# A change to a kernel

A Trainium2 kernel in raw Bass. Each change is traced through the code before it is run; then its result is given, and at the end why.

## The inputs

From the reference program:

~~~python
D_MODEL = 2048
BATCH = 1
SEQ = 256
DEPTH = 1
CHUNK = 64
N_MIXERS = 4
CONV_KERNEL = 31
LN_EPS = 1e-5
RWKV_HEAD_DIM = 64
RWKV_HEADS = D_MODEL // RWKV_HEAD_DIM
DECAY_LORA = 96
AAA_LORA = 96
GATE_LORA = 256
GN_EPS = 64e-5
SHORT_KERNEL = 3
FOX_HEAD_DIM = 128
FOX_HEADS = D_MODEL // FOX_HEAD_DIM
Q_BLOCK = 128
D_FF = 4 * D_MODEL
RMS_EPS = 1e-6
D_MIX = D_MODEL
D_POOL = D_MIX // 2
POOL_WINDOWS = (2, 4, 8, 16)
N_POOL_GROUPS = len(POOL_WINDOWS)
POOL_GROUP = D_POOL // N_POOL_GROUPS
D_ATTN = D_MIX - D_POOL
N_HEADS = 8
HEAD_DIM = D_ATTN // N_HEADS
IDX_HEADS = 16
IDX_DIM = 64
INDEXER_SCALE = (IDX_HEADS * IDX_DIM) ** -0.5
MAX_TOPK = 256
N_BUCKETS = 32
MAX_DISTANCE = 128
PEER_HEADS = 8
PEER_KEYS = 128
N_EXPERTS = PEER_KEYS * PEER_KEYS
PEER_QDIM = 256
PEER_HALF = PEER_QDIM // 2
PEER_TOPK = 16
PEER_CHUNK = 128
ALPHA = (2 * DEPTH) ** 0.25
BETA = (8 * DEPTH) ** -0.25
NEG_INF = -1e30
D_IN = sum(SPLIT_SIZES)
_drawn_inputs = setup_inputs
def setup_inputs(seed=0):
    out = dict(first_inputs(seed))
    for name, value in second_inputs(seed + 1).items():
        if name != "x":
            out[name + "_2"] = value
    return out
def setup_inputs(seed=0):
    import zlib
    import numpy as np
    out = dict(_drawn_inputs(seed))
    spreads = {}
    factors = {'norm1_g': 3.041,
     'cc_b_in': 3.117,
     'cc_ln_g': 2.944,
     'cc_ln_b': 3.298,
     'ln2_b_2': 2.79,
     'norm2_g': 3.358,
     'cc_dw_b': 3.354,
     'cc_b_out': 3.996}
    for name, (base, spread) in spreads.items():
        noise = np.random.default_rng([zlib.crc32(name.encode()), seed]).standard_normal(out[name].shape)
        drawn = base * np.exp(spread * noise) if base else spread * noise
        out[name] = __import__('jax').numpy.asarray(drawn.astype(out[name].dtype))
    for name, factor in factors.items():
        out[name] = (out[name] * factor).astype(out[name].dtype)
    return out
~~~

## The kernel

This version passes the check below. Parts that the changes do not touch are left out, as marked.

~~~python
from contextlib import ExitStack
import concourse.bass as bass
from concourse import mybir
F32 = mybir.dt.float32
F32R = mybir.dt.float32r
U32 = mybir.dt.uint32
ACT = mybir.ActivationFunctionType
ALU = mybir.AluOpType
AX = mybir.AxisListType.X
P = 128
TOK = 256
NT = TOK // P
D = 2048
KT = D // P
D_FF = 4 * D
TAPS = 31
PAD = TAPS - 1
PE_TAPS, LAST_TAPS = 2, 11
CONV_STEPS = 2 * (TAPS - PE_TAPS + 1)
LAST_STEPS = 2 * (TAPS - LAST_TAPS + 1)
LN_EPS, RMS_EPS = 1e-5, 1e-6
# ... lines 22 to 34 left out
SLOTS = PEER_HEADS * PEER_TOPK
RING = 8
DENSE = 1472
CUTS = (0, 512, 1024, DENSE)
# ... lines 39 to 42 left out
G_IN, G_OUT, G_MLP, G_PROJ, G_MIX, G_QRY, G_END = 0, 8, 12, 44, 54, 58, 62
SUBS = 8
# ... lines 45 to 47 left out
PROJ_ORDER = (8, 9, 0, 1, 4, 5, 2, 3, 6, 7)
def build(nc, a, out):
    with ExitStack() as ctx:
        def sem(name):
            return ctx.enter_context(nc.semaphore(name))
        def at(name, offset, shape, dtype=F32):
            return nc.alloc_sbuf_tensor_at(name, [shape[0], *shape[1:]], dtype, offset=offset)
        KB = 1024
        base = (nc.sbuf_base + 63) // 64 * 64
        o_x, o_t, o_ah, o_al = base, base + 16 * KB, base + 32 * KB, base + 48 * KB
        o_raw, o_hi, o_lo = base + 64 * KB, base + 96 * KB, base + 112 * KB
        o_z = base + 128 * KB
        o_c = o_z + 64 * KB
        X = at("X", o_x, [P, KT, TOK])
        T = at("T", o_t, [P, KT, TOK])
        fold = T[:, KT - 4:KT]
        A = at("A", o_ah, [P, 2, KT, TOK], F32R)
        assert o_al == o_ah + KT * TOK * 4
# ... lines 66 to 70 left out
        o = o_c + C_END * 4
        VT = at("VT", o, [P, V_END]); o += V_END * 4
        dwT = at("dwT", o, [P, KT, 32]); o += KT * 32 * 4
        mean_sb = at("mean_sb", o, [P, TOK]); o += TOK * 4
# ... lines 75 to 90 stand in the diff
        B_hi, B_lo = B[:, 0], B[:, 1]
        upad = at("upad", o_z + 48 * KB, [P, 2, PAD + TOK])
        sig = at("sig", o_z + 51 * KB, [P, 2, TOK])
        diag = at("diag", o_z + 53 * KB, [P, 2, LAST_TAPS, P])
# ... lines 95 to 100 left out
        wt = at("wt", o_z + 48 * KB, [P, KT, 144])
# ... lines 102 to 152 left out
        rows = at("rows", o_raw, [P, RING, D])
# ... lines 154 to 167 left out
        gb = at("gb", base, [P, 2, D])
        y = at("y", base + 16 * KB, [P, NT, D])
        mixed = at("mixed", base + 32 * KB, [P, NT, D])
        def psum(name):
# ... lines 172 to 177 stand in the diff
        raw_in = sems(*[f"raw_in{c}" for c in range(4)])
        hi_done, lo_done = sems("hi_done", "lo_done")
        sub_used = sem("sub_used")
        bank_done = sems(*[f"bank_done{m}" for m in range(4)])
        bank_free = sems(*[f"bank_free{m}" for m in range(4)])
        passed = sem("passed")
        consts_in, cst2_in, rows_in = sems("consts_in", "cst2_in", "rows_in")
        part_in = sems(*[f"part_in{c}" for c in range(4)])
        xsq_ok, xsc_ok = sems("xsq_ok", "xsc_ok")
        xadd_ok, ssq_ok, sum_ok, proj_ok = sems("xadd_ok", "ssq_ok", "sum_ok", "proj_ok")
        vt_ps, vt_ok, x_ps, x_ok = sems("vt_ps", "vt_ok", "x_ps", "x_ok")
        rbB_ok, brow_ps, brow_ok, brow_out = sems("rbB_ok", "brow_ps", "brow_ok", "brow_out")
        conv_step, dve_step, diag_ok, taps_ps = sems("conv_step", "dve_step", "diag_ok", "taps_ps")
        rsq_ok, hidh_ok, hid_ok = sems("rsq_ok", "hidh_ok", "hid_ok")
        NORMS = ("rms1", "lnc", "rms2", "rms3", "ln1")
        n_mean, n_meansb, n_cent, n_sq, n_var, n_eps, n_root, n_out, n_hi, n_op = (
# ... lines 194 to 200 stand in the diff
        idx_ps, idx_rel, idx_acc = sems("idx_ps", "idx_rel", "idx_acc")
        v_ps, v_ok, lg_ps, lg_ok, cen_ok, exp_ok, prob_ok = sems(
            "v_ps", "v_ok", "lg_ps", "lg_ok", "cen_ok", "exp_ok", "prob_ok")
        pT_ps, pT_ok, att_ps, att_hi, att_lo = sems("pT_ps", "pT_ok", "att_ps", "att_hi", "att_lo")
        subk_in, subT_ps, subT_ok, hn_ps, hn_ok = sems("subk_in", "subT_ps", "subT_ok", "hn_ps", "hn_ok")
        key_ps, key_ok, gcen_ok, gexp_ok, eid_ok = sems(
            "key_ps", "key_ok", "gcen_ok", "gexp_ok", "eid_ok")
        row_in = sems(*[f"row_in{j}" for j in range(RING)])
        row_used, ering_ok, dots_ok, gelu_ok, coef_ok = sems("row_used", "ering_ok", "dots_ok", "gelu_ok", "coef_ok")
        keyT_ps, keyT_ok, coefT_ps, coefT_ok, oh_ok, quad_ps, mat_ok = sems(
            "keyT_ps", "keyT_ok", "coefT_ps", "coefT_ok", "oh_ok", "quad_ps", "mat_ok")
        key_neg_ok = sem("key_neg_ok")
        vhi_ok, vlo_ok, ghi_ok, glo_ok, piece_used, vring_ok = sems(
            "vhi_ok", "vlo_ok", "ghi_ok", "glo_ok", "piece_used", "vring_ok")
        alpha_ps, rest_ok, mixed_ok = sems("alpha_ps", "rest_ok", "mixed_ok")
        gb_in, var_ok, rt_ok, y_ok, y_out = sems("gb_in", "var_ok", "rt_ok", "y_ok", "y_out")
# ... lines 217 to 238 left out
        def _(sp):
# ... lines 240 to 244 left out
            def chunk(c, view, g, G):
                sp.wait_ge(lo_done, G * SUBS + (2 * c + 2 - SUBS))
# ... lines 247 to 249 left out
            for c in range(4):
                cols = slice(c * D // 4, (c + 1) * D // 4)
                sp.dma_start(xnat[:, :, cols], a["x"][0].rearrange("(t p) d -> p t d", p=P)[:, :, cols]
                             ).then_inc(part_in[c], 16)
# ... lines 254 to 256 left out
            with sp.Fori(1, G_OUT) as g:
                for c in range(4):
                    sp.wait_ge(lo_done, g * SUBS + (2 * c + 2 - SUBS))
# ... lines 260 to 276 left out
            def value_rows(i, slot):
                sp.dma_start(v_raw[:, slot], w_v[bass.ds(i, 1)].rearrange("o p n -> (o p) n")
                             ).then_inc(part_in[slot], 16)
# ... lines 280 to 287 left out
            for i, name in enumerate(("ln2_g", "ln2_b")):
                sp.dma_start(gb[:, i, :], a[name].broadcast_to([P, D])).then_inc(gb_in, 16)
            for t in range(NT):
                for half in range(2):
                    cols = slice(half * D // 2, (half + 1) * D // 2)
                    sp.wait_ge(y_ok, 2 * t + half + 1)
                    sp.dma_start(out[0, t * P:(t + 1) * P, cols], y[:, t, cols]).then_inc(y_out, 16)
            sp.wait_ge(y_out, 2 * 16 * NT)
        @block.gpsimd
        def _(pool):
            with pool.Fori(0, G_END) as G:
                for s in range(SUBS):
                    pool.wait_ge(hi_done, G * SUBS + (s + 1))
                    nc.gpsimd.tensor_tensor(w_lo[:, s % 4], raw[:, s // 2, 2 * (s % 2):2 * (s % 2) + 2, :],
                                            w_hi[:, s % 4].bitcast(F32), ALU.subtract).then_inc(lo_done, 1)
            def gather(table, t, first, n):
                with pool.Fori(0, n // (2 * RING)) as r:
                    for half in range(2):
# ... lines 306 to 308 left out
                        pool.wait_ge(ering_ok, 2 * r + (half + 1 + first // RING))
                        for j in range(RING):
                            pool.wait_ge(row_used, (2 * r + half) * RING + (first + j + 1))
# ... lines 312 to 339 left out
            half = SLOTS // RING
# ... lines 341 to 345 left out
        def _(pe):
            def group(hi, lo, G, ready, base, step, order, hooks, both=None):
                for s in range(SUBS):
# ... lines 349 to 351 left out
                    pe.wait_ge(lo_done, G * SUBS + (s + 1))
                    for m in range(4):
                        if s == 0:
                            pe.wait_ge(bank_free[m], G + 1)
                        for k in range(2):
                            wh = w_hi[:, s % 4, k, order[m] * P:(order[m] + 1) * P]
                            wl = w_lo[:, s % 4, k, order[m] * P:(order[m] + 1) * P]
                            dst, kt = bank[m][:, 0:TOK], 2 * s + k
# ... lines 360 to 368 left out
                        if s == SUBS - 1:
                            last.then_inc(bank_done[m], 1)
                    if s < SUBS - 1:
# ... lines 372 to 377 left out
            def column_means(dst, src, ready, done):
                for k in range(KT):
                    ready(k)
                    last = nc.tensor.matmul(dst[:, 0:TOK], ones, src[:, k, :], start=(k == 0), stop=(k == KT - 1))
                last.then_inc(done, 1)
            def mean_of_sum(ready, value, done):
                pe.wait_ge(ready, value)
                nc.tensor.matmul(misc[0][:, 0:TOK], ones, tile_sum[:], start=True, stop=True).then_inc(done, 1)
            for m in range(4):
                pe.sem_inc(bank_free[m], 1)
            pe.wait_ge(consts_in, 16 * 12)
            nc.tensor.transpose(bank[0][:, 0:P], vrow[:, 0, :], ident)
            nc.tensor.transpose(bank[0][:, P:V_END], vrow[0:V_END - P, 1, :], ident[0:V_END - P, 0:V_END - P]
# ... lines 391 to 417 stand in the diff
                if h >= 4:
                    pe.wait_ge(brow_ok, h - 3)
                nc.tensor.matmul(misc[h % 4][:, 0:384], rbB[:, h, :], cst[0:BUCKETS, C_HOT:C_HOT + 384],
                                 start=True, stop=True).then_inc(brow_ps, 1)
            def taps(g, n=PE_TAPS):
                pe.wait_ge(brow_ok, HEADS)
                pe.wait_ge(diag_ok, g * (2 * PE_TAPS) + 2 * n)
                for i in range(2):
# ... lines 426 to 430 left out
                    last.then_inc(taps_ps, 1)
            with pe.Fori(1, 8) as g:
                group(A_hi, A_lo, g, n_op["rms1"], 0, 1, swap, {1: lambda: taps(g - 1)})
            taps(7, LAST_TAPS)
            pe.wait_ge(bank_free[0], 9)
            column_means(bank[0], Z, lambda k: pe.wait_ge(conv_step, CONV_STEPS * (k // 2 + 1) if k < 14 else 7 * CONV_STEPS + LAST_STEPS),
                         n_mean["lnc"])
            column_means(misc[1], T, lambda k: pe.wait_ge(n_sq["lnc"], k // 4 + 1), n_var["lnc"])
            groups(B_hi, B_lo, G_OUT, 4, n_op["lnc"], both=B)
# ... lines 440 to 447 left out
            def index_scores(b, heads):
                nk = P * (b + 1)
                per = 512 // nk
# ... lines 451 to 461 left out
            pe.wait_ge(n_out["rms3"], 2 * KT)
# ... lines 463 to 492 left out
            def logits(b, at_bank):
                nk = P * (b + 1)
                per = 512 // nk
# ... lines 496 to 546 left out
            pe.wait_ge(sum_ok, KT)
            nc.tensor.matmul(misc[0][:, 0:TOK], ones, mix_sum[:], start=True, stop=True).then_inc(n_mean["ln1"], 1)
            column_means(misc[1], T, lambda k: pe.wait_ge(n_sq["ln1"], k // 4 + 1), n_var["ln1"])
# ... lines 550 to 588 left out
            def turn_weights(t):
# ... lines 590 to 592 left out
                nc.tensor.transpose(misc[2][:, 0:P], coef[:, t, :], ident).then_inc(coefT_ps, 1)
# ... lines 594 to 622 left out
            def value_products(R, final=False):
                for u in range(4):
                    pe.wait_ge(glo_ok, 4 * R + (u + 1))
                    pe.wait_ge(vlo_ok, 4 * R + (u + 1))
                    for c in range(PIECES):
                        cols = slice(CUTS[c], CUTS[c + 1])
                        vh, vl = v_hi[u % 2][:, cols], v_lo[:, u, cols]
                        for t in range(NT):
                            dst = acc[t][c][:, 0:CUTS[c + 1] - CUTS[c]]
                            gh, gl = g_hi[:, u % 2, t, :], g_lo[:, u % 2, t, :]
                            nc.tensor.matmul(dst, gh, vh, start=False, stop=False)
                            nc.tensor.matmul(dst, gh, vl, start=False, stop=False)
                            last = nc.tensor.matmul(dst, gl, vh, start=False, stop=final and u == 3)
# ... lines 636 to 640 left out
        def _(act):
            def round_sub(G, s, raw_count):
                act.wait_ge(raw_in[s // 2], raw_count)
                if s >= 4:
                    act.wait_ge(sub_used, G * 7 + (s - 3))
                elif s == 3:
                    if not (isinstance(G, int) and G == 0):
                        act.wait_ge(bank_done[3], G)
# ... lines 649 to 656 stand in the diff
                if not last:
                    for s in range(3):
                        round_sub(G + 1, s, then)
            def landed(G):
                return (G + 9) * 16
            def squares(n, src):
                for p in range(4):
                    act.wait_ge(n_cent[n], p + 1)
                    nc.scalar.activation(T[:, 4 * p:4 * p + 4, :], src[:, 4 * p:4 * p + 4, :], ACT.Square
                                         ).then_inc(n_sq[n], 1)
            def take_root(n):
                act.wait_ge(n_eps[n], 1)
                nc.scalar.activation(root[:], rstd[:], ACT.Sqrt).then_inc(n_root[n], 1)
            def rms_tiles(n, g, base):
                for m in range(4):
                    k = 4 * g + m
                    act.wait_ge(n_out[n], k + 1)
                    nc.scalar.copy(A_hi[:, k, :], T[:, k, :]).then_inc(n_hi[n], 1)
                    if base + k >= 4:
                        act.wait_ge(ssq_ok, base + k - 3)
                    nc.scalar.activation(xsq[:, m, :], X[:, k, :], ACT.Square).then_inc(n_sq[n], 1)
            VEC = (("norm1_g", V_N1), ("norm2_g", V_N2), ("final_g", V_FIN), ("cc_b_in", V_BV), ("cc_dw_b", V_DWB),
                   ("cc_ln_g", V_LNG), ("cc_ln_b", V_LNB), ("cc_b_out", V_BOUT), ("ln1_g", V_L1G),
                   ("ln1_b", V_L1B), ("pool_scale", V_PSC))
            for name, col in VEC:
                v = a[name].rearrange("(r c) -> r c", c=P) if name == "final_g" else a[name][0].rearrange("(r c) -> r c", c=P)
# ... lines 683 to 703 stand in the diff
                for i in range(2):
                    for j in taps:
# ... lines 706 to 732 stand in the diff
            act.wait_ge(brow_ok, HEADS)
            act.dma_start(scratch.rearrange("(h p x) -> p h x", p=P, x=384), brow[:]).then_inc(brow_out, 16)
# ... lines 735 to 747 stand in the diff
                    nc.scalar.activation(T[:, k, :], Z[:, k, :], ACT.Silu, bias=VT[:, V_LNB + k:V_LNB + k + 1],
# ... lines 749 to 756 stand in the diff
                    act.wait_ge(bank_done[m], G + 1)
                    act.sem_inc(passed, 1)
                    nc.scalar.copy(fold[:, m, :], bank[m][:, TOK:2 * TOK]).then_inc(fold_ok, 1)
# ... lines 760 to 766 stand in the diff
                        nc.scalar.activation(relu[:, m, :], sq[:, m, :], ACT.Relu).then_inc(relu_ok, 1)
                    for m in range(4):
                        act.wait_ge(relu_ok, q * 16 + (4 * g + m + 1))
                        nc.scalar.activation(B_hi[:, 4 * g + m, :], relu[:, m, :], ACT.Square).then_inc(hidh_ok, 1)
                    act.wait_ge(hidh_ok, q * 16 + (4 * g + 4))
            def mlp_out(q):
                with act.Fori(0, 4) as g:
                    G = q * 8 + g + (G_MLP + 4)
                    ahead(G, landed(G), landed(G + 1))
# ... lines 776 to 779 left out
            with act.Fori(1, 3) as q:
                mlp_in(q)
                mlp_out(q)
# ... lines 783 to 790 stand in the diff
                act.wait_ge(n_op["rms3"], KT)
                act.wait_ge(n_mean["rms3"], 1)
                act.wait_ge(brow_out, 16)
# ... lines 794 to 796 left out
            def mixer_tables():
                act.dma_start(poolw[:], a["pool_w"][0].rearrange("g (c p) n -> p g c n", p=P)).then_inc(poolw_in, 16)
                for h in range(HEADS):
                    first = h * P * 384 + P - 1
                    act.dma_start(BT[:, h, :], scratch[first:first + P * 383].rearrange("(p x) -> p x", x=383)[:, 0:TOK]
                                  ).then_inc(BT_in, 16)
            def keys_twice():
                act.wait_ge(wt_in, 64)
                nc.scalar.copy(wt[:, :, 0:64], wt[:, :, 64:128]).then_inc(wt2_ok, 1)
            def tail():
                act.wait_ge(tail_ps, 1)
                act.wait_ge(n_op["rms3"], KT)
                nc.scalar.copy(kidx[:], misc[0][:, 0:TOK]).then_inc(tail_ok, 1)
                nc.scalar.mul(widx[:], misc[1][:, 0:32].rearrange("p (t h) -> p t h", t=NT), IDX_SCALE
                              ).then_inc(tail_ok, 1)
            def index_relu(first):
# ... lines 813 to 826 left out
            def values(i):
                for kb in range(NT):
                    act.wait_ge(v_ps, 2 * i + kb + 1)
                    nc.scalar.copy(vnat[:, kb, 512 * i:512 * i + 512], misc[2 + kb][:]).then_inc(v_ok, 1)
            def turned(b, before):
                for r in range(2 * (b + 1)):
                    act.wait_ge(pT_ps, before + r + 1)
                    nc.scalar.copy(pT[b][:, 4 * r:4 * r + 4, :], misc[r][:].rearrange("p (i q) -> p i q", i=4)
# ... lines 835 to 837 left out
                exponent(0)
            middles = {1: keys_twice, 2: index_relu(0), 4: mixer_tables, 9: values_and_exponent}
            after = {0: small_weights, 1: tail, 2: index_relu(4), 3: index_relu(8), 6: pool_scaled,
# ... lines 841 to 847 stand in the diff
            act.wait_ge(bank_done[3], G_MIX)
            for p in range(2):
                act.wait_ge(pm_ok, 4 * p + 4)
                nc.scalar.copy(A_hi[:, 4 * p:4 * p + 4, :], proj[:, 4 * p:4 * p + 4, :]).then_inc(pm_hi, 1)
            values(1)
            for n, (b, i) in enumerate(((1, 0), (0, 0), (1, 1), (0, 1))):
# ... lines 854 to 859 stand in the diff
            nc.scalar.copy(mean_sb[:], misc[0][:, 0:TOK]).then_inc(n_meansb["ln1"], 1)
            act.dma_start(subk[:], a["peer_subkeys"][0].rearrange("i k d -> k i d")).then_inc(subk_in, 16)
            squares("ln1", X)
            take_root("ln1")
            for p in range(4):
                act.wait_ge(n_out["ln1"], 4 * (p + 1))
                nc.scalar.copy(A_hi[:, 4 * p:4 * p + 4, :], X[:, 4 * p:4 * p + 4, :]).then_inc(n_hi["ln1"], 1)
            def subkeys():
                act.wait_ge(subT_ps, 1)
                nc.scalar.copy(subT[:], misc[0][:, 0:2 * P].rearrange("p (i k) -> p i k", i=2)).then_inc(subT_ok, 1)
            def scores(g):
                def work():
                    for t in range(NT):
                        act.wait_ge(key_ps, 2 * g + t + 1)
                        nc.scalar.copy(s_sc[t][:, 4 * g:4 * g + 4, :],
                                       misc[2 * (g % 2) + t][:].rearrange("p (i k) -> p i k", i=4)).then_inc(key_ok, 1)
                return work
            for g in range(4):
                G = G_QRY + g
                ahead(G, landed(G), landed(G + 1), last=g == 3, middle=scores(g - 1) if g else subkeys)
                for m in range(4):
                    act.wait_ge(bank_done[m], G + 1)
                    nc.scalar.copy(qh[:, 4 * g + m, :], bank[m][:, 0:TOK]).then_inc(bank_free[m], 1)
            scores(3)()
            def hot_quad(r, h):
                q, first = 2 * r + h, 8 * r + 4 * h
                act.wait_ge(quad_ps, q + 1)
                act.sem_inc(passed, 1)
                for k in range(2):
                    for i in range(4):
                        nc.scalar.activation(hot[:, h, k, i, :], cst[:, C_IOTA:C_IOTA + KEYS], ACT.Abs,
                                             bias=neg_key[:, k, bass.ds(first + i, 1)]).then_inc(oh_ok, 1)
# ... lines 892 to 897 left out
                for i in range(4):
                    nc.scalar.activation(hot[:, h, 0, i, :], hot[:, h, 0, i, :], ACT.Copy,
                                         scale=coefT[:, 0, bass.ds(first + i, 1)]).then_inc(oh_ok, 1)
# ... lines 901 to 905 left out
            def weigh(t):
                act.wait_ge(dots_ok, SLOTS // RING * (t + 1))
                nc.scalar.activation(gelu[:, t, :], dots[:, t, :], ACT.Gelu).then_inc(gelu_ok, 1)
                act.wait_ge(coefT_ps, t + 1)
                nc.scalar.copy(coefT[:, t, :], misc[2][:, 0:P]).then_inc(coefT_ok, 1)
# ... lines 911 to 913 left out
            def value_high(R, u, cols):
                if cols.start == 0:
                    act.wait_ge(part_in[u], 16 * R + 32)
                    act.wait_ge(piece_used, 12 * R + (3 * u + 2))
                nc.scalar.copy(v_hi[u % 2][:, cols], v_raw[:, u, cols]).then_inc(vhi_ok, 1)
            def weights_high(R, u):
                act.wait_ge(piece_used, 12 * R + (3 * u + 3))
                nc.scalar.copy(g_hi[:, u % 2], wmat[:, :, bass.ds(4 * R + u, 1), :]
# ... lines 922 to 932 left out
                for h in range(2):
                    weights_out(0, r, h)
                    hot_quad(r + 1, h)
# ... lines 936 to 941 stand in the diff
            value_high(0, 0, early)
            value_high(0, 0, late)
            weigh(1)
# ... lines 945 to 952 left out
                value_high(0, u, late)
            with act.Fori(1, KEYS // 4) as R:
                for u in range(4):
# ... lines 956 to 961 stand in the diff
            acc = ((bank[0], bank[1], misc[0]), (bank[2], bank[3], misc[1]))
            for t in range(NT):
                for c in range(PIECES):
                    nc.scalar.copy(mixed[:, t, CUTS[c]:CUTS[c + 1]], acc[t][c][:, 0:CUTS[c + 1] - CUTS[c]]
                                   ).then_inc(mixed_ok, 1)
                nc.scalar.copy(mixed[:, t, DENSE:D], rest[:, t, :]).then_inc(mixed_ok, 1)
            for t in range(NT):
                act.wait_ge(var_ok, t + 1)
                nc.scalar.activation(fstat[:, t, 3:4], fstat[:, t, 2:3], ACT.Sqrt).then_inc(rt_ok, 1)
        @block.vector
        def _(dve):
# ... lines 973 to 976 left out
            def reciprocal_root(n, ps, eps, done):
                dve.wait_ge(done, 1)
                V.tensor_scalar(rstd[:], ps[:, 0:TOK], eps, None, ALU.add).then_inc(n_eps[n], 1)
                dve.wait_ge(n_root[n], 1)
                step(V.reciprocal(rstd[:], root[:]))
            def low_part(n, p, src, hi, lo):
# ... lines 983 to 985 left out
            def centre(n, src):
                dve.wait_ge(n_meansb[n], 1)
                for p in range(4):
                    V.tensor_tensor(src[:, 4 * p:4 * p + 4, :], src[:, 4 * p:4 * p + 4, :],
                                    over_tiles(mean_sb[:], 4), ALU.subtract).then_inc(n_cent[n], 1)
            def rms_tiles(n, g, gain, base):
                for m in range(4):
                    k = 4 * g + m
                    V.tensor_scalar(T[:, k, :], X[:, k, :], VT[:, gain + k:gain + k + 1], None, ALU.mult
                                    ).then_inc(n_out[n], 1)
                for m in range(4):
                    k = 4 * g + m
                    dve.wait_ge(n_hi[n], k + 1)
                    V.tensor_tensor(A_lo[:, k, :], T[:, k, :], A_hi[:, k, :].bitcast(F32), ALU.subtract
# ... lines 1000 to 1002 left out
                        V.tensor_copy(tile_sum[:], xsq[:, m, :]).then_inc(ssq_ok, 1)
                    else:
                        dve.wait_ge(ssq_ok, base + k)
# ... lines 1006 to 1027 stand in the diff
                                    None, ALU.mult).then_inc(n_out["rms1"], 1)
                if r:
                    low_pair(r - 1)
            low_pair(7)
            dve.wait_ge(rows_in, 32)
            V.tensor_copy(rbB[:], rb[:].unsqueeze(2).broadcast_to([BUCKETS, HEADS, P])).then_inc(rbB_ok, 1)
            def tap(g, i, j):
                return dwT[:, bass.ds(2 * g + i, 1), j:j + 1].rearrange("p o j -> p (o j)")
            dve.wait_ge(vt_ok, 2)
            dve.wait_ge(brow_ok, HEADS)
            def convolve(g, first, steps):
                for i in range(2):
                    dve.wait_ge(bank_done[2 + i], g + 1)
                    dve.wait_ge(bank_free[i], g + 2)
                    V.scalar_tensor_tensor(upad[:, i, PAD:PAD + TOK], bank[2 + i][:, 0:TOK],
                                           VT[:, bass.ds(V_BV + i + 2 * g, 1)], sig[:, i, :], ALU.add, ALU.mult
                                           ).then_inc(bank_free[2 + i], 1)
                for n in range(steps):
                    j, i = n // 2 + first, n % 2
# ... lines 1047 to 1055 left out
                    if j < TAPS:
                        V.scalar_tensor_tensor(z if j == TAPS - 1 else partial, upad[:, i, j:j + TOK], tap(g, i, j),
                                               partial, ALU.mult, ALU.add).then_inc(conv_step, 1)
                    else:
                        dve.wait_ge(taps_ps, 2 * g + (i + 1))
                        V.tensor_tensor(z, z, misc[2 + i][:, 0:TOK], ALU.add).then_inc(conv_step, 1)
# ... lines 1062 to 1067 left out
            for p in range(4):
                V.tensor_tensor(Z[:, 4 * p:4 * p + 4, :], Z[:, 4 * p:4 * p + 4, :], over_tiles(rstd[:], 4),
                                ALU.mult).then_inc(n_out["lnc"], 1)
# ... lines 1071 to 1073 left out
            for g in range(4):
                for m in range(4):
                    k = 4 * g + m
                    dve.wait_ge(bank_done[m], G_OUT + g + 1)
                    step(V.tensor_tensor(X[:, k, :], bank[m][:, TOK:2 * TOK], X[:, k, :], ALU.add))
                    V.scalar_tensor_tensor(X[:, k, :], bank[m][:, 0:TOK], VT[:, V_BOUT + k:V_BOUT + k + 1], X[:, k, :],
                                           ALU.add, ALU.add).then_inc(bank_free[m], 1)
                for m in range(4):
                    dve.wait_ge(bank_free[m], G_OUT + g + 2)
                rms_tiles("rms2", g, V_N2, 0)
            def folded(q, G, g, late):
                for m in range(4):
                    dve.wait_ge(fold_ok, q * 32 + (16 * late + 4 * g + m + 1))
                    V.tensor_tensor(sq[:, m, :], bank[m][:, 0:TOK], fold[:, m, :], ALU.add).then_inc(bank_free[m], 1)
            def mlp_in(q):
                for g in range(4):
                    G = q * 8 + (G_MLP + g)
                    folded(q, G, g, 0)
                    for m in range(4):
                        dve.wait_ge(relu_ok, q * 16 + (4 * g + m + 1))
                        V.tensor_tensor(sq[:, m, :], relu[:, m, :], relu[:, m, :], ALU.mult).then_inc(rsq_ok, 1)
# ... lines 1095 to 1100 left out
            def mlp_out(q, last=False):
                for g in range(4):
                    G = q * 8 + (G_MLP + 4 + g)
# ... lines 1104 to 1121 left out
            def read_out(i):
                G, first = G_PROJ + i, 4 * PROJ_ORDER[i]
# ... lines 1124 to 1130 left out
            def accumulate(b, heads, fill, before=0):
                nk = P * (b + 1)
                per = 512 // nk
                for i, h in enumerate(heads):
# ... lines 1135 to 1138 left out
                    V.scalar_tensor_tensor(score[:, 0:nk], misc[n % 4][:, (i % per) * nk:(i % per + 1) * nk],
                                           widx[:, b, h:h + 1], score[:, 0:nk] if before + i else causal(b),
                                           ALU.mult, ALU.add).then_inc(idx_acc, 1)
            def causal(b):
                return cst[:, C_CAUSAL + b * TOK:C_CAUSAL + b * TOK + P * (b + 1)]
            def keep_best(b):
                nk = P * (b + 1)
                dve.wait_ge(idx_acc, IDX_HEADS * (NT - b))
                src = score
                for _ in range(TOPK // 8):
                    step(V.max(top8[:], src[:, 0:nk]))
                    step(V.match_replace(work[:, 0:nk], top8[:], src[:, 0:nk], TAKEN))
                    src = work
# ... lines 1152 to 1155 left out
            for k in range(KT):
                V.scalar_tensor_tensor(X[:, k, :], X[:, k, :], VT[:, V_FIN + k:V_FIN + k + 1], rstd[:],
                                       ALU.mult, ALU.mult).then_inc(n_out["rms3"], 1)
# ... lines 1159 to 1170 left out
            for g, w in enumerate(WINDOWS):
                v = proj[:, 2 * g:2 * g + 2, :]
                src, d = 0, 1
                step(V.tensor_copy(pbuf[:, 0, :, 16:16 + TOK], v))
                while d < w:
                    step(V.tensor_tensor(pbuf[:, 1 - src, :, 16:16 + TOK], pbuf[:, src, :, 16:16 + TOK],
                                         pbuf[:, src, :, 16 - d:16 - d + TOK], ALU.add))
                    src, d = 1 - src, 2 * d
                step(V.tensor_tensor(pbuf[:, src, :, 16:16 + TOK], pbuf[:, src, :, 16:16 + TOK],
                                     over_tiles(cst[:, C_CNT + g * TOK:C_CNT + (g + 1) * TOK], 2), ALU.mult))
                V.tensor_tensor(v, pbuf[:, src, :, 16:16 + TOK], v, ALU.subtract).then_inc(pooled_ok, 1)
# ... lines 1182 to 1186 left out
            def softmax_in(b, fills):
                nk, l = P * (b + 1), L[b][:]
                per = 512 // nk
# ... lines 1190 to 1292 left out
            def gates(t):
                g3 = gate[:, t, :].rearrange("p (h k) -> p h k", k=16)
                dve.wait_ge(gexp_ok, t + 1)
                step(V.tensor_reduce(gsum[:, t, :], g3, AX, ALU.add))
                step(V.reciprocal(gsum[:, t, :], gsum[:, t, :]))
                step(V.tensor_tensor(g3, g3, gsum[:, t, :].unsqueeze(2).broadcast_to([P, PEER_HEADS, 16]), ALU.mult))
# ... lines 1299 to 1395 left out
            for t in range(NT):
# ... lines 1397 to 1399 left out
                for half in range(2):
                    cols = slice(half * D // 2, (half + 1) * D // 2)
# ... lines 1402 to 1448 left out
~~~

## The check

Each version is built for the chip and then run in the instruction-level simulator with its race detector on. The run must end, and the outputs must be finite and agree with the reference within bounds. A version can fail by a data race, a semaphore race, a deadlock, NaN or inf, wrong values, a read of memory that it has not written, or a refusal by the build. The simulator fills memory that was never written with NaN and refuses most reads of bytes that still belong to an earlier tile.

## Change 1, to the kernel above

~~~diff
--- before.py
+++ after.py
@@ -75,16 +75,17 @@
         root = at("root", o, [P, TOK]); o += TOK * 4
         rstd = at("rstd", o, [P, TOK]); o += TOK * 4
         rb = at("rb", o, [BUCKETS, HEADS]); o += 64
+        warm = at("warm", o, [P, 8]); o += 64
         assert o <= nc.sbuf_usable_end, (o, nc.sbuf_usable_end)
         ident = cst[:, C_ID:C_ID + P]
         ones = cst[:, C_ONE:C_ONE + P]
         alpha_id = cst[:, C_ALPHA:C_ALPHA + P]
         xnat = at("xnat", o_z + 16 * KB, [P, NT, D])
         xsc = at("xsc", o_z + 32 * KB, [P, NT, D])
-        dwn = at("dwn", o_x, [32, D])
-        vrow = at("vrow", o_x + 8 * KB, [P, 2, P])
+        dwn = at("dwn", o_z + 56 * KB, [P, D // 4])
+        vrow = at("vrow", o_al + 8 * KB, [P, 2, P])
         rbB = at("rbB", o_z + 44 * KB, [BUCKETS, HEADS, P])
-        xstat = at("xstat", o_x + 13 * KB, [P, NT, 8])
+        xstat = at("xstat", o_al + 13 * KB, [P, NT, 8])
         brow = at("brow", o_z + 32 * KB, [P, HEADS, 384])
         Z = at("Z", o_z, [P, KT, TOK])
         B = at("B", o_z + 16 * KB, [P, 2, KT, TOK], F32R)
@@ -172,6 +173,7 @@
             return ctx.enter_context(nc.psum_tensor(name, [P, 512], F32))
         bank = [psum(f"bank{m}") for m in range(4)]
         misc = [psum(f"misc{m}") for m in range(4)]
+        x_banks = misc + bank[1:4] + bank[0:1]
         scratch = nc.dram_tensor("bias_rows", [HEADS * P * 384], F32).ap()
         def sems(*names):
             return [sem(n) for n in names]
@@ -194,7 +196,7 @@
             {n: sem(f"{n}_{what}") for n in NORMS if n[0] == "l" or what in ("out", "hi", "op")
              or n != "rms1" and what in ("mean", "sq", "eps", "root")}
             for what in ("mean", "meansb", "cent", "sq", "var", "eps", "root", "out", "hi", "op"))
-        silu_ok, pads_xeps_ok = sems("silu_ok", "pads_xeps_ok")
+        silu_ok, xeps_ok = sems("silu_ok", "xeps_ok")
         fold_ok, relu_ok = sems("fold_ok", "relu_ok")
         wt_in, wt2_ok, poolw_in, BT_in, tail_ps, tail_ok = sems("wt_in", "wt2_ok", "poolw_in", "BT_in", "tail_ps", "tail_ok")
         pooled_ok, pool_ps, pm_ok, pm_hi, mix_op = sems("pooled_ok", "pool_ps", "pm_ok", "pm_hi", "mix_op")
@@ -391,27 +393,34 @@
                                 ).then_inc(vt_ps, 1)
             def turn_taps():
                 pe.wait_ge(rows_in, 32)
-                pe.wait_ge(pads_xeps_ok, 1)
                 pe.wait_ge(n_out["rms1"], KT)
-                for k in range(KT):
-                    last = nc.tensor.transpose(misc[3][:, 32 * k:32 * k + 32], dwn[:, k * P:(k + 1) * P], ident[0:32, 0:32])
+                for b in range(4):
+                    last = nc.tensor.transpose(misc[3][:, 4 * TAPS * b:4 * TAPS * (b + 1)], dwn[0:4 * TAPS, b * P:(b + 1) * P],
+                                               ident[0:4 * TAPS, 0:4 * TAPS])
                 last.then_inc(vt_ps, 1)
-            def to_channels(src, done, free, per):
-                for r in range(KT // 2):
-                    if r >= 4:
-                        pe.wait_ge(free, per * (r - 3))
-                    for i in range(4):
-                        k, t = 2 * r + i // 2, i % 2
-                        last = nc.tensor.transpose(misc[r % 4][:, i * P:(i + 1) * P], src[:, t, k * P:(k + 1) * P], ident)
-                    last.then_inc(done, 1)
-            pe.wait_ge(xsc_ok, 2)
-            to_channels(xsc, x_ps, n_out["rms1"], 2)
+            def to_channels(src, r, dst):
+                for i in range(4):
+                    k, t = 2 * r + i // 2, i % 2
+                    last = nc.tensor.transpose(dst[:, i * P:(i + 1) * P], src[:, t, k * P:(k + 1) * P], ident)
+                last.then_inc(x_ps, 1)
+            for r in range(KT // 2):
+                pe.wait_ge(part_in[r // 2], 16)
+                if r == 7:
+                    pe.wait_ge(vt_ok, 1)
+                to_channels(xnat, r, x_banks[r])
+            for r in range(KT // 2):
+                pe.wait_ge(xsc_ok, 2 if r < 4 else 4)
+                if r < 4:
+                    pe.wait_ge(x_ok, r + 1)
+                else:
+                    pe.wait_ge(n_out["rms1"], 2 * (r - 3))
+                to_channels(xsc, r, misc[r % 4])
+            pe.wait_ge(x_ok, 8)
             pe.wait_ge(vt_ok, 1)
             swap = (2, 3, 0, 1)
             groups(A_hi, A_lo, G_IN, 1, n_op["rms1"], order=swap, hooks={6: turn_taps})
             pe.wait_ge(vt_ok, 2)
-            to_channels(xnat, x_ps, x_ok, 1)
-            pe.wait_ge(x_ok, 8)
+            pe.wait_ge(n_out["rms1"], KT)
             pe.wait_ge(cst2_in, 16)
             pe.wait_ge(rbB_ok, 1)
             for h in range(HEADS):
@@ -649,8 +658,8 @@
                 elif not (isinstance(G, int) and G == 0):
                     act.wait_ge(sub_used, G * 7 + (s - 2))
                 nc.scalar.copy(w_hi[:, s % 4], raw[:, s // 2, 2 * (s % 2):2 * (s % 2) + 2, :]).then_inc(hi_done, 1)
-            def ahead(G, now, then, last=False, middle=None):
-                for s in range(3, SUBS):
+            def ahead(G, now, then, last=False, middle=None, first=3):
+                for s in range(first, SUBS):
                     round_sub(G, s, now)
                 if middle:
                     middle()
@@ -683,21 +692,26 @@
                 act.dma_start(vrow[col % P:col % P + v.shape[0], col // P, :], v).then_inc(
                     consts_in, 16)
             act.dma_start(rb[:], a["rel_bias"]).then_inc(rows_in, 16)
-            act.wait_ge(pads_xeps_ok, 1)
-            act.dma_start(dwn[0:TAPS, :], a["cc_dw"][0]).then_inc(rows_in, 16)
+            act.dma_start(dwn[0:4 * TAPS, :], a["cc_dw"][0].rearrange("j (c n) -> (j c) n", c=4)).then_inc(rows_in, 16)
+            def load_table(function, n):
+                nc.scalar.activation(warm[:, n:n + 1], warm[:, 7:8], function)
+            load_table(ACT.Sqrt, 0)
             for c in range(4):
                 act.wait_ge(part_in[c], 16)
-                for t in range(NT):
-                    nc.scalar.activation(T[:, 8 * t + 2 * c:8 * t + 2 * c + 2, :],
-                                         xnat[:, t, 512 * c:512 * c + 512].rearrange("p (k n) -> p k n", k=2),
-                                         ACT.Square, accum_out=xstat[:, t, c:c + 1]).then_inc(xsq_ok, 1)
-            act.wait_ge(pads_xeps_ok, 2)
+                nc.scalar.activation(T[:, 2 * c:2 * c + 2, :], xnat[:, 0, 512 * c:512 * c + 512].rearrange("p (k n) -> p k n", k=2),
+                                     ACT.Square, accum_out=xstat[:, 0, c:c + 1]).then_inc(xsq_ok, 1)
+            act.wait_ge(xeps_ok, 1)
             nc.scalar.activation(xstat[:, :, 6], xstat[:, :, 5], ACT.Sqrt).then_inc(xsq_ok, 1)
             act.wait_ge(vt_ps, 1)
             nc.scalar.copy(VT[:], bank[0][:, 0:V_END]).then_inc(vt_ok, 1)
-            for s in range(3):
+            for r in range(8):
+                act.wait_ge(x_ps, r + 1)
+                nc.scalar.copy(X[:, 2 * r:2 * r + 2, :], x_banks[r][:].rearrange("p (k t) -> p k t", k=2)).then_inc(x_ok, 1)
+            for s in range(2):
                 round_sub(0, s, 32)
             for r in range(8):
+                if r == 2:
+                    round_sub(0, 2, 32)
                 act.wait_ge(n_out["rms1"], 2 * r + 2)
                 nc.scalar.copy(A_hi[:, 2 * r:2 * r + 2, :], T[:, 2 * r:2 * r + 2, :]).then_inc(n_hi["rms1"], 1)
             def tap_diagonals(g, taps):
@@ -706,27 +720,26 @@
                         nc.scalar.activation(diag[:, i, j, :], ident, ACT.Copy,
                                              scale=dwT[:, bass.ds(2 * g + i, 1), j:j + 1].rearrange("p o j -> p (o j)")
                                              ).then_inc(diag_ok, 1)
-            def gates(g):
+            def sigmoids(g):
                 for i in range(2):
                     act.wait_ge(bank_done[i], g + 1)
                     act.wait_ge(bank_free[2 + i], g + 1)
                     act.sem_inc(passed, 1)
                     nc.scalar.activation(sig[:, i, :], bank[i][:, 0:TOK], ACT.Sigmoid,
                                          bias=VT[:, bass.ds(V_BG + i + 2 * g, 1)]).then_inc(bank_free[i], 1)
+            def gates(g):
+                sigmoids(g)
                 if not (isinstance(g, int) and g == 0):
                     act.wait_ge(taps_ps, 2 * g)
                     act.sem_inc(passed, 1)
                 tap_diagonals(g, range(PE_TAPS))
             def taps_in():
                 act.wait_ge(vt_ps, 2)
-                nc.scalar.copy(dwT[:], misc[3][:].rearrange("p (k j) -> p k j", j=32)).then_inc(vt_ok, 1)
+                nc.scalar.copy(dwT[:, :, 0:TAPS].rearrange("p (c b) j -> p b c j", c=4),
+                               misc[3][:, 0:16 * TAPS].rearrange("p (b j c) -> p b c j", b=4, c=4)).then_inc(vt_ok, 1)
             ahead(0, 32, 64, middle=taps_in)
             act.wait_ge(vt_ok, 2)
             gates(0)
-            for r in range(8):
-                act.wait_ge(x_ps, r + 9)
-                nc.scalar.copy(X[:, 2 * r:2 * r + 2, :], misc[r % 4][:].rearrange("p (k t) -> p k t", k=2)
-                               ).then_inc(x_ok, 1)
             for h in range(HEADS):
                 act.wait_ge(brow_ps, h + 1)
                 nc.scalar.copy(brow[:, h, :], misc[h % 4][:, 0:384]).then_inc(brow_ok, 1)
@@ -735,13 +748,20 @@
             with act.Fori(1, 7) as g:
                 ahead(g, (g + 1) * 32, (g + 2) * 32)
                 gates(g)
-            ahead(7, 8 * 32, landed(8))
-            tap_diagonals(7, range(PE_TAPS, LAST_TAPS))
-            gates(7)
+            for s in range(3, SUBS):
+                round_sub(7, s, 8 * 32)
+                if s == 3:
+                    act.wait_ge(taps_ps, 14)
+                tap_diagonals(7, range(LAST_TAPS)[(s - 3) * LAST_TAPS // 5:(s - 2) * LAST_TAPS // 5])
+            for s in range(3):
+                round_sub(8, s, landed(8))
+            sigmoids(7)
+            load_table(ACT.Sqrt, 1)
             act.wait_ge(n_mean["lnc"], 1)
             nc.scalar.copy(mean_sb[:], bank[0][:, 0:TOK]).then_inc(n_meansb["lnc"], 1)
             squares("lnc", Z)
             take_root("lnc")
+            load_table(ACT.Silu, 2)
             for p in range(4):
                 act.wait_ge(n_out["lnc"], p + 1)
                 for k in range(4 * p, 4 * p + 4):
@@ -749,8 +769,14 @@
                                          scale=VT[:, V_LNG + k:V_LNG + k + 1]).then_inc(silu_ok, 1)
                 act.wait_ge(silu_ok, 4 * (p + 1))
                 nc.scalar.copy(B_hi[:, 4 * p:4 * p + 4, :], T[:, 4 * p:4 * p + 4, :]).then_inc(n_hi["lnc"], 1)
+            MORE = 7
+            def four_more(G):
+                for s in range(3, MORE):
+                    round_sub(G, s, landed(G))
             for g in range(4):
-                ahead(G_OUT + g, landed(G_OUT + g), landed(G_OUT + g + 1))
+                G = G_OUT + g
+                ahead(G, landed(G), landed(G + 1), first=MORE if g else 3)
+                four_more(G + 1)
                 rms_tiles("rms2", g, 0)
             def fold_banks(G):
                 for m in range(4):
@@ -760,7 +786,7 @@
             def mlp_in(q):
                 for g in range(4):
                     G = q * 8 + (G_MLP + g)
-                    ahead(G, landed(G), landed(G + 1))
+                    ahead(G, landed(G), landed(G + 1), first=MORE if isinstance(q, int) and q == 0 and g == 0 else 3)
                     fold_banks(G)
                     for m in range(4):
                         act.wait_ge(bank_free[m], G + 2)
@@ -783,8 +809,9 @@
             mlp_in(3)
             for g in range(4):
                 G = G_MLP + 28 + g
-                ahead(G, landed(G), landed(G + 1))
+                ahead(G, landed(G), landed(G + 1), first=MORE if g else 3)
                 fold_banks(G)
+                four_more(G + 1)
                 rms_tiles("rms3", g, KT)
             def small_weights():
                 take_root("rms3")
@@ -841,7 +868,7 @@
                      8: lambda: exponent(1), 9: lambda: turned(1, 0)}
             for i in range(10):
                 G = G_PROJ + i
-                ahead(G, landed(G), landed(G + 1), middle=middles.get(i))
+                ahead(G, landed(G), landed(G + 1), middle=middles.get(i), first=3 if i else MORE)
                 if i in after:
                     after[i]()
             turned(0, 4)
@@ -854,6 +881,7 @@
                 act.wait_ge(att_ps, n + 1)
                 nc.scalar.copy(A_hi[:, 8 + 4 * i:12 + 4 * i, b * P:(b + 1) * P],
                                misc[n][:].rearrange("p (i q) -> p i q", i=4)).then_inc(att_hi, 1)
+            load_table(ACT.Sqrt, 3)
             with act.Fori(G_MIX, G_QRY) as G:
                 ahead(G, landed(G), landed(G + 1))
             act.wait_ge(n_mean["ln1"], 1)
@@ -936,6 +964,7 @@
             for h in range(2):
                 weights_out(0, SLOTS // RING - 1, h)
             soft(1)
+            load_table(ACT.Gelu, 4)
             act.wait_ge(keyT_ps, 2)
             nc.scalar.copy(keyT[:], misc[1][:, 0:2 * P].rearrange("p (s n) -> p s n", s=2)).then_inc(keyT_ok, 1)
             early, late = slice(0, EARLY), slice(EARLY, DENSE)
@@ -956,6 +985,7 @@
                     value_high(R, u, early)
                     weights_high(R, u)
                     value_high(R, u, late)
+            load_table(ACT.Sqrt, 5)
             act.wait_ge(piece_used, 2 * PIECES + KEYS * PIECES)
             act.wait_ge(glo_ok, KEYS)
             act.wait_ge(row_used, (NT + 2) * (SLOTS // RING) * RING + RING)
@@ -1006,22 +1036,29 @@
                         V.tensor_tensor(tile_sum[:], tile_sum[:], xsq[:, m, :], ALU.add).then_inc(ssq_ok, 1)
             dve.sem_inc(rsq_ok, 4)
             dve.sem_inc(row_used, RING)
-            V.memset(dwn[:], 0.0).then_inc(pads_xeps_ok, 1)
             step(V.memset(upad[:, :, 0:PAD], 0.0), hold=False)
+            for c in range(4):
+                dve.wait_ge(part_in[c], 16)
+                x1 = xnat[:, 1, 512 * c:512 * c + 512]
+                V.tensor_tensor_reduce(out=T[:, 8 + 2 * c:10 + 2 * c, :].rearrange("p k n -> p (k n)"), in0=x1, in1=x1, scale=1.0,
+                                       scalar=0.0, op0=ALU.mult, op1=ALU.add, accum_out=xstat[:, 1, c:c + 1]
+                                       ).then_inc(xsq_ok, 1)
             dve.wait_ge(xsq_ok, 4 * NT)
             step(V.tensor_reduce(xstat[:, :, 4], xstat[:, :, 0:4], AX, ALU.add))
-            V.tensor_scalar(xstat[:, :, 5], xstat[:, :, 4], 1.0 / D, RMS_EPS, ALU.mult, ALU.add).then_inc(pads_xeps_ok, 1)
+            V.tensor_scalar(xstat[:, :, 5], xstat[:, :, 4], 1.0 / D, RMS_EPS, ALU.mult, ALU.add).then_inc(xeps_ok, 1)
             dve.wait_ge(xsq_ok, 4 * NT + 1)
             step(V.reciprocal(xstat[:, :, 7], xstat[:, :, 6]))
-            for t in range(NT):
-                V.tensor_scalar(xsc[:, t, :], xnat[:, t, :], xstat[:, t, 7:8], None, ALU.mult).then_inc(xsc_ok, 1)
+            for half in range(2):
+                cols = slice(half * D // 2, (half + 1) * D // 2)
+                for t in range(NT):
+                    V.tensor_scalar(xsc[:, t, cols], xnat[:, t, cols], xstat[:, t, 7:8], None, ALU.mult).then_inc(xsc_ok, 1)
             dve.wait_ge(vt_ok, 1)
             def low_pair(r):
                 dve.wait_ge(n_hi["rms1"], r + 1)
                 V.tensor_tensor(A_lo[:, 2 * r:2 * r + 2, :], T[:, 2 * r:2 * r + 2, :],
                                 A_hi[:, 2 * r:2 * r + 2, :].bitcast(F32), ALU.subtract).then_inc(n_op["rms1"], 1)
             for r in range(8):
-                dve.wait_ge(x_ps, r + 1)
+                dve.wait_ge(x_ps, r + 9)
                 for i in range(2):
                     k = 2 * r + i
                     V.tensor_scalar(T[:, k, :], misc[r % 4][:, i * TOK:(i + 1) * TOK], VT[:, V_N1 + k:V_N1 + k + 1],
~~~

### Trace

1. Hunks in order.
- New SBUF tensor `warm` [128, 8]. `dwn` becomes [128, 512] at o_z+56K. `vrow` and `xstat` move from X's bytes to o_al+8K and o_al+13K.
- `x_banks` = misc0..3, bank1..3, bank0.
- `pads_xeps_ok` is renamed `xeps_ok`.
- PE: `turn_taps` does 4 transposes of 124 partitions. The xnat transposes go first, into `x_banks`, then the xsc ones into misc. Waits on `part_in`, `vt_ok`, `xsc_ok`, `x_ok`, `n_out["rms1"]`.
- `ahead` gains `first`.
- ACT: dwn DMA reshaped, `load_table` added (reads `warm[:, 7:8]`), squares for t=0 only, X copies moved early, `round_sub(0, 2)` delayed.
- `sigmoids` split out; `taps_in` gets a new layout.
- Group 7 unrolled, with `tap_diagonals` in five slices; `load_table` calls 1 and 2.
- `four_more`, `MORE = 7` at G_OUT, `mlp_in`, the last MLP groups and G_PROJ.
- `load_table` calls 3, 4, 5.
- DVE: memset of dwn removed, t=1 squares through `tensor_tensor_reduce`, xsc in halves, `x_ps` wait becomes r+9.

2. `warm`: who writes column 7 before it is read? `load_table` issues `nc.scalar.activation(warm[:, n:n + 1], warm[:, 7:8], function)`. The calls use n = 0, 1, 2, 3, 4, 5, so the writes reach columns 0 to 5 only. The name is new in this diff, so every use of it stands in the diff, and there is no memset, DMA or copy into `warm[:, 7:8]`. Could another tensor cover the bytes? `warm` starts 64 bytes after `rb` starts, at the end of the constant area above o_c. `rb` is [32, 8] fp32, 32 bytes, and ends before it. Column 7 is at byte 28 of `warm`, which no other printed allocation reaches. The first call, `load_table(ACT.Sqrt, 0)`, follows only DMA issues on the ACT queue, so it is the first ACT compute instruction of this stretch. It reads 128 partitions × 4 bytes that nothing has written, on every schedule. The result is never consumed, so no NaN reaches an output; the read itself is the fault.

3. Placement of `vrow` and `xstat` in A_lo's bytes. A_lo is 16 KiB at o_al, 1 KiB per k. `vrow` (1 KiB) overlays k=8, `xstat` (64 B) overlays k=13. `low_pair(4)` writes k=8, 9 after `n_hi` ≥ 5 and after `dve.wait_ge(vt_ok, 1)`; vt_ok=1 follows the VT copy, which waits `vt_ps` from the vrow transposes. `low_pair(6)` writes k=12, 13. The last xstat readers are the xsc instructions. The chain is xsc_ok=4 → PE transposes r≥4 → x_ps → n_out → n_hi → low_pair(6). Both overlays are ordered by semaphores.

4. `dwn` at o_z+56K..58K. `diag` covers o_z+53K plus 2·11·128·4 = 11 KiB, so 53K..64K, and overlaps it. The first diag write is in `gates(0)`, after `act.wait_ge(vt_ok, 2)`. vt_ok=2 comes from `taps_in`, which waits vt_ps=2, the last dwn transpose. The reads of dwn end before diag is written. With the memset gone, the DMA writes partitions 0..123, all 512 columns, and the transposes read `dwn[0:4 * TAPS, ...]` only, so no unwritten row is touched. The removed wait `pads_xeps_ok ≥ 1` guarded only that memset.

5. Tap layout. Row 4j+c of dwn holds channels 512c+n. Transpose b gives misc3[p, 124b + 4j + c] = dw[j, 512c + 128b + p]; the columns run to 496 ≤ 512. The channel tile is k = 4c+b. The copy views the destination as `p (c b) j` with c=4, and the source as `p (b j c)`, both ordered to p b c j. These match. Column 31 of dwT is now unwritten; `tap(g, i, j)` is guarded by `j < TAPS`, and diagonals use j ≤ 10.

6. `xeps_ok` has one increment now and `act.wait_ge(xeps_ok, 1)` matches it. `xsq_ok`: ACT gives 4, DVE gives 4, DVE waits for 8, which needs all of them; the ninth is the Sqrt, gated by xeps_ok. ACT writes T[0:8] and xstat[:, 0], DVE writes T[8:16] and xstat[:, 1]: disjoint. `tensor_tensor_reduce` takes two SBUF inputs from the same start partition; whether the builder accepts this form with `accum_out` the Trainium skill does not say.

7. PSUM banks at the start. r=0..3 go to misc0..3, r=4..6 to bank1..3, r=7 to bank0 after `vt_ok ≥ 1`, so VT has been copied out. ACT copies X after x_ps ≥ r+1. Is there a cycle? ACT needs xeps_ok, which needs only part_in and the squares, then vt_ps=1, already issued ahead of the PE loop. No cycle. Second loop: r=0 waits xsc_ok ≥ 2 (first half of both t, k 0..7) and x_ok ≥ 1; r=3 waits x_ok ≥ 4; r=4 waits xsc_ok ≥ 4 and n_out ≥ 2, the DVE reads of misc0; r=7 waits n_out ≥ 8. DVE waits x_ps ≥ r+9, which is 9..16 for these transposes. `pe.wait_ge(x_ok, 8)` frees bank0..3 before group 0. `turn_taps` waits n_out ≥ 16 before writing misc3. X no longer shares bytes with dwn, vrow or xstat, so its early writes are clear.

8. Delayed `round_sub(0, 2, 32)` at r=2. The order of hi_done stays s=0, 1, 2, 3, and for G=0 it waits only on raw_in. The count is unchanged.

9. Group 7 diagonals. The slices are [0:2], [2:4], [4:6], [6:8], [8:11]: 11 taps × 2 = 22 increments. diag_ok reaches 7·4 + 22 = 50, and `taps(7, LAST_TAPS)` waits 7·4 + 2·11 = 50. The first slice waits taps_ps ≥ 14, given by `taps(6)` in hook 1 of group 7, which needs diag_ok=28 from `gates(6)` and sub 0, all issued earlier. The overwrite of diag is ordered and no cycle forms.

10. `four_more`. At g=0: subs 3..7 of G=8, 0..2 of 9, then 3..6 of 9; at g=1 `first=7` gives sub 7. Each sub is issued once, in order. `round_sub(G+1, 6)` waits sub_used ≥ 7(G+1)+3, so PE must be in group G+1, needing bank_free from DVE's read-out of G. Those DVE lines precede DVE's `rms_tiles(g)`, so no ACT work issued after `four_more` is needed. At g=3 the next group is G=12, whose operand `n_op["rms2"]` depends on ACT's `rms_tiles("rms2", 3)`, issued after `four_more(12)`. Subs 0..2 of G=12 use k 0..5 if readiness is per tile, which earlier g supply; the deciding PE lines 349 to 351 are left out. The same holds at G=44. `mlp_in(0)` with an int q takes `first=MORE`; that call site is also left out.

11. Later `load_table` calls write columns 1 to 5, which nothing reads, and repeat the read of column 7. Same-engine neighbours touch other tensors.

12. Weighing. Layout, counts and bank reuse close on printed waits. A deadlock at `four_more` rests on unprinted lines and would come far later. The read of `warm[:, 7:8]` in `load_table(ACT.Sqrt, 0)` is certain on every schedule and comes at the very start. The NaN it would yield stays in `warm`, so the forecast is a failure by a read of memory never written; a pass needs the simulator to let that read through.

Verdict before the run: it reads memory that it has not written, or goes out of bounds (chance of passing: 14 in 100).

### Result

The version read memory that it had not written, or went out of bounds.

~~~text
RuntimeError: Attempt to read data for sbuf tensor warm_62 (id: 19) accessed memory that's uninitialized
~~~

## Trying a fix

Step 2 found this fault: the message names `warm`, the tensor whose column 7 `load_table(ACT.Sqrt, 0)` reads with no writer. A repair can write `warm[:, 7:8]` and order ACT behind it; a DVE memset counted on `xeps_ok` does both, covers all six calls and needs no new semaphore.

~~~diff
--- before.py
+++ after.py
@@ -696,4 +696,5 @@
             def load_table(function, n):
                 nc.scalar.activation(warm[:, n:n + 1], warm[:, 7:8], function)
+            act.wait_ge(xeps_ok, 1)
             load_table(ACT.Sqrt, 0)
             for c in range(4):
@@ -701,5 +702,5 @@
                 nc.scalar.activation(T[:, 2 * c:2 * c + 2, :], xnat[:, 0, 512 * c:512 * c + 512].rearrange("p (k n) -> p k n", k=2),
                                      ACT.Square, accum_out=xstat[:, 0, c:c + 1]).then_inc(xsq_ok, 1)
-            act.wait_ge(xeps_ok, 1)
+            act.wait_ge(xeps_ok, 2)
             nc.scalar.activation(xstat[:, :, 6], xstat[:, :, 5], ACT.Sqrt).then_inc(xsq_ok, 1)
             act.wait_ge(vt_ps, 1)
@@ -1037,4 +1038,5 @@
             dve.sem_inc(rsq_ok, 4)
             dve.sem_inc(row_used, RING)
+            V.memset(warm[:, 7:8], 0.0).then_inc(xeps_ok, 1)
             step(V.memset(upad[:, :, 0:PAD], 0.0), hold=False)
             for c in range(4):
~~~

The memset gives `xeps_ok` its first count and ACT waits for it before the first read; later calls follow on the same queue. The `tensor_scalar` gives the second count, which ACT now awaits. That second increment needs ACT's squares through `xsq_ok`, so it is ordered after the first wait and no cycle arises. The remaining risk is a fault hidden behind this early stop, in `four_more` or the `tensor_tensor_reduce` form; it weighs less than the closed fault. Chance of passing: 82 in 100.

The patched version passed the check.

The pass confirms that `warm[:, 7:8]` was the one fault that this check catches; the patched version was not run on a chip. The patch cures it: the bytes are written and the first read waits for the write. It gives up ScalarE's free start, since the first `load_table` and the squares queued behind it now wait for VectorE's memset. No run tested `four_more` or another hunk alone.

## Why change 1 failed

The deciding rule is the checker's, shown by the first run: an activation's read of SBUF bytes never written, like this one, stops the run, whether or not the result is used. Nothing had to protect these lines before the change, because neither `warm` nor `load_table` existed.

On a chip (not run) the code points to no harm: the results land in columns 0 to 5 of `warm`, which no printed line reads, and the Trainium skill, "ScalarE activation tables: per-element evaluation and per-set limits", gives NaN and infinite inputs defined special results. Only the checker objects.

The trace in hindsight. Step 2 decided it, and it holds.

The patched version differs from the failing one only in the memset of `warm[:, 7:8]` and the waits on `xeps_ok`, so its pass settles, for the build and the simulator alone, three open doubts: the builder accepts `tensor_tensor_reduce` with `accum_out` (step 6), `four_more` does not deadlock at G=12 or G=44, and, very likely, the first `mlp_in` call takes `first=MORE` (step 10). Step 10 rested on left-out TensorE lines and a left-out call site, and said so; step 2's claim about covering allocations rested on printed ones only.

To carry over. When a change adds a dummy instruction only for its side effect, such as an activation that loads a table early, find the line that writes its input bytes and the wait that orders that write before the first call. An unused output does not excuse a read of unwritten SBUF in the simulator.
